# A change to a kernel

A Trainium2 kernel in Tile. Each change is traced through the code before it is run; then its result is given, and at the end why.

## The inputs

From the reference program:

~~~python
D_MODEL = 1024
BATCH = 1
SEQ = 512
DEPTH = 1
CTX_LEN = 256
GRID_W = 64
ROPE_BASE = 10000.0
NORM_EPS = 1e-6
DA_HEADS = 4
DA_QK_DIM = 64
DA_V_DIM = 2 * DA_QK_DIM
DA_WIDTH = DA_HEADS * DA_V_DIM
Q_BLOCK = 128
GLA_HEADS = 4
GLA_K_DIM = 64
GLA_V_DIM = 128
GLA_WIDTH = GLA_HEADS * GLA_V_DIM
GLA_GATE_RANK = 16
GLA_GATE_TAU = 16.0
GLA_CHUNK = 64
MIX_WIDTH = DA_WIDTH + GLA_WIDTH
IN_PROJ_SIZES = (DA_HEADS * 2 * DA_QK_DIM, DA_HEADS * 2 * DA_QK_DIM, DA_WIDTH,
                 GLA_HEADS * GLA_K_DIM, GLA_HEADS * GLA_K_DIM, GLA_WIDTH, GLA_WIDTH,
                 GLA_GATE_RANK, GLA_GATE_RANK)
IN_PROJ_DIM = sum(IN_PROJ_SIZES)
N_GROUPS = 4
EXPERTS_PER_GROUP = 8
N_EXPERTS = N_GROUPS * EXPERTS_PER_GROUP
TOP_K = 2
EXPERT_HIDDEN = 512
DISPATCH_BLOCK = 128
DEPTH_2 = 2
N_BRANCHES = 3
NA_HEADS = 8
NA_HEAD_DIM = 64
NA_WIDTH = NA_HEADS * NA_HEAD_DIM
NA_WIN_H = 8
NA_WIN_W = 16
GM_GROUPS = 4
GM_CHUNK = 128
GM_GROUP_DIM = 128
MLA_HEADS = 8
MLA_Q_RANK = 256
def setup_inputs(seed=0):
    out = dict(first_inputs(seed))
    for name, value in second_inputs(seed + 1).items():
        if name != "x":
            out[name + "_2"] = value
    return out
def setup_inputs(seed=0):
    import zlib
    import numpy as np
    out = dict(_drawn_inputs(seed))
    spreads = {}
    factors = {'norm_mix_g': 7.044,
     'norm_ffn_g': 3.747,
     'da_lambda': 8.0,
     'da_subln_g': 8.0,
     'gla_gate_b': 5.829,
     'gla_norm_g': 8.0,
     'router_group_b': 8.0,
     'router_expert_b': 7.042,
     'final_norm_g': 2.71,
     'ctx_2': 3.259,
     'g_norm1_2': 8.0,
     'g_norm2_2': 4.594,
     'na_q_gain_2': 8.0,
     'na_k_gain_2': 8.0,
     'na_rpb_2': 34.104,
     'gm_ln_g_2': 8.0,
     'gm_ln_b_2': 8.0,
     'gm_b_s_2': 8.0,
     'mla_cq_gain_2': 8.0,
     'mla_ckv_gain_2': 8.0,
     'mla_q_gain_2': 8.0,
     'mla_k_gain_2': 8.0}
    for name, (base, spread) in spreads.items():
        noise = np.random.default_rng([zlib.crc32(name.encode()), seed]).standard_normal(out[name].shape)
        drawn = base * np.exp(spread * noise) if base else spread * noise
        out[name] = jnp.asarray(drawn.astype(out[name].dtype))
    for name, factor in factors.items():
        out[name] = (out[name] * factor).astype(out[name].dtype)
    return out
~~~

## The kernel

This version passes the check below. Parts that the changes do not touch are left out, as marked.

~~~python
import math
from contextlib import ExitStack, nullcontext
import concourse.bass as bass
import concourse.tile as tile
from concourse import mybir
from concourse._compat import with_exitstack
F32 = mybir.dt.float32
F32R = mybir.dt.float32r
I32 = mybir.dt.int32
AF = mybir.ActivationFunctionType
OP = mybir.AluOpType
AX = mybir.AxisListType
P = 128
D = 1024
KD = 8
EPS = 1e-6
NE = 32
CAP = 64
OVF = -(-(1024 - CAP) // CAP)
MAXB = -(-(512 - CAP) // CAP)
NONE = 4096
LAMBDA_INIT = 0.8 - 0.6 * math.exp(-0.3 * 0)
T2, WA, RAW, HL, AT = 35, 14, 4, 6, 9
EARLY = 8
CTX_SPEED = 1.1
MOD_SPEED = 0.4
PRIOR = 30
FIRST = 70.0
JOIN = 75.0
NP = 3
FILL_SPEED = 0.15
PRO_SPEED = 0.3
ROUTE_SPEED = 0.5
class Heap:
    COLS = dict(t2=512, wa=1024, raw=1024, hl=1024, at=768)
    def __init__(self, tc, st, **bufs):
        self.pool = st.enter_context(tc.tile_pool(name="heap", bufs=1))
        self.bufs = bufs
    def get(self, tag, name, dt=F32):
        return self.pool.tile([P, self.COLS[tag]], dt, name=name, tag=tag, bufs=self.bufs[tag])
    def many(self, count, n, name, dt=F32, tag="t2"):
        per = self.COLS[tag] // n
        out = []
        for i in range(0, count, per):
            t = self.get(tag, f"{name}{i}", dt)
            out += [t[:, j * n:(j + 1) * n] for j in range(min(per, count - i))]
        return out
class Stream:
    def __init__(self, gen, speed=1.0, weights=True, prior=None):
        self.gen, self.speed, self.weights, self.prior = gen, speed, weights, prior
        self.t, self.hold, self.done = 0.0, False, False
    def step(self):
        try:
            with self.prior() if self.prior else nullcontext():
                c = next(self.gen)
        except StopIteration:
            self.done, self.hold = True, False
            return 0.0
        self.t += abs(c) / self.speed
        self.hold = c < 0
        return c
def weave(main, back=()):
    every = list(main) + list(back)
    for s in every:
        s.t = 0.0
    while any(not s.done for s in main) or any(s.hold for s in every):
        live = [s for s in every if not s.done]
        held = [s for s in live if s.hold]
        if held:
            live = [s for s in live if s.hold or not s.weights]
        if all(s.done for s in main):
            live = held
        yield abs(min(live, key=lambda v: v.t).step())
def drain(gen):
    for _ in gen:
        pass
def chain(*gens):
    for g in gens:
        yield from g
class Gen:
    def __init__(self, ctx, tc, A, out, parts):
        self.ctx, self.tc, self.nc, self.A, self.out, self.parts = ctx, tc, tc.nc, A, out, parts
        self.cp = ctx.enter_context(tc.tile_pool(name="consts", bufs=1))
        self.sp = ctx.enter_context(tc.tile_pool(name="smalls", bufs=1))
        self.pm = ctx.enter_context(tc.tile_pool(name="psum", bufs=1, space=bass.MemoryType.PSUM))
        self.H = Heap(tc, ctx, t2=T2, wa=WA, raw=RAW, hl=HL, at=AT)
        self.uid, self.carved, self.X, self.place = 0, None, None, self.mm
    def nm(self, s):
        self.uid += 1
        return f"{s}_{self.uid}"
    def mm(self, name="mm"):
        return self.pm.tile([P, 512], F32, name=self.nm(name), tag="mm", bufs=2)
    def tp(self, name="tp"):
        return self.pm.tile([P, 512], F32, name=self.nm(name), tag="tp", bufs=2)
    def dd(self, name="dd"):
        return self.pm.tile([P, 1024], F32, name=self.nm(name), tag="dd", bufs=2)
    def small(self, n, name="s", dt=F32, bufs=4):
        return self.sp.tile([P, n], dt, name=self.nm(name), tag=f"{name}{n}", bufs=bufs)
    def t2(self, name, dt=F32):
        return self.H.get("t2", self.nm(name), dt)
    def wa(self, name, dt=F32):
        return self.H.get("wa", self.nm(name), dt)
    def at(self, name, dt=F32):
        return self.H.get("at", self.nm(name), dt)
    def many(self, count, n, name, dt=F32, tag="t2"):
        return self.H.many(count, n, self.nm(name) + "_", dt, tag)
    def cc(self, n, dt=F32):
        if not self.carved or self.carved[1] + n > 256:
            self.carved = [self.cp.tile([P, 256], F32, name=self.nm("cc")), 0]
        t = self.carved[0][:, self.carved[1]:self.carved[1] + n]
        self.carved[1] += n
        return t if dt == F32 else t.bitcast(dt)
    def load(self, t, src):
        self.nc.sync.dma_start(t, src)
        return t
    def const(self, name, shape=None, dt=F32):
        src = self.A[name]
        n = math.prod((src.shape if shape is None else shape)[1:])
        t = self.cc(n, dt)
        if len(src.shape) == 3:
            t = t.rearrange("p (a b) -> p a b", a=src.shape[1])
        return self.load(t, src)
    def copy_act(self, out, in_, scale=1.0):
        self.nc.scalar.activation(out, in_, AF.Copy, scale=scale)
    def split(self, hi, lo, src):
        self.nc.scalar.activation(hi, src, AF.Copy)
        self.nc.vector.tensor_tensor(lo, src, hi.bitcast(F32), op=OP.subtract)
    def split_gain(self, hi, lo, ps, g):
        self.nc.scalar.activation(hi, ps, AF.Copy, scale=g)
        self.nc.vector.scalar_tensor_tensor(lo, ps, g, hi.bitcast(F32), op0=OP.mult, op1=OP.subtract)
    def load_split(self, src, width):
        out = []
        total = src.shape[-1]
        for o in range(0, total, 1024):
            m = min(1024, total - o)
            raw = self.load(self.H.get("raw", self.nm("wr"))[:, :m], src[:, o:o + m])
            hi, lo = (self.H.get("hl", self.nm("w" + c), F32R)[:, :m] for c in "hl")
            self.split(hi, lo, raw)
            out += [(hi[:, j:j + width], lo[:, j:j + width]) for j in range(0, m, width)]
        return out
    def mm3(self, out, pairs):
        mm, n = self.nc.tensor.matmul, len(pairs)
        for i, ((ah, al), (bh, bl)) in enumerate(pairs):
            mm(out, ah, bh, start=i == 0, stop=False)
            mm(out, ah, bl, start=False, stop=False)
            mm(out, al, bh, start=False, stop=i == n - 1)
    def rows(self, ps, h, t, w):
        sl = slice(t * P, t * P + P)
        self.mm3(ps, [((x[0][:, sl], x[1][:, sl]), y) for x, y in zip(h, w)])
    def colsT(self, ps, w, m, h):
        sl = slice(m * P, m * P + P)
        self.mm3(ps, [((y[0][:, sl], y[1][:, sl]), x) for x, y in zip(h, w)])
    def tr(self, out, in_):
        k = in_.shape[0]
        self.nc.tensor.transpose(out, in_, self.ident[:k, :k])
    def rsqrt(self, ss, cols, inv_n):
        nc = self.nc
        v, y, u = (self.small(cols, "rs", bufs=6) for _ in range(3))
        yi = y.bitcast(I32)
        nc.vector.tensor_scalar(v, ss, inv_n, EPS, op0=OP.mult, op1=OP.add)
        nc.vector.tensor_scalar(yi, v.bitcast(I32), 1, None, op0=OP.logical_shift_right)
        nc.vector.tensor_scalar(yi, yi, -1.0, float(0x5f3759df), op0=OP.mult, op1=OP.add)
        for _ in range(3):
            nc.vector.tensor_tensor(u, y, y, op=OP.mult)
            nc.vector.scalar_tensor_tensor(u, u, -0.5, v, op0=OP.mult, op1=OP.mult)
            nc.vector.scalar_tensor_tensor(y, u, 1.5, y, op0=OP.add, op1=OP.mult)
        return y
    def squares(self, xs, n):
        st = []
        for k, x in enumerate(xs):
            self.stat(st, k, x, n)
        return st
    def stat(self, st, k, x, n):
        nc = self.nc
        sq = self.t2("sq")[:, :n]
        if k % 2:
            nc.vector.tensor_tensor(sq, x, x, op=OP.mult)
        else:
            nc.scalar.activation(sq, x, AF.Square)
        if k in (0, KD - 1):
            st.append(sq)
        else:
            nc.gpsimd.tensor_tensor(st[0], st[0], sq, op=OP.add)
    def rms(self, st, n):
        acc, T = self.tp("ss"), n // P
        for t in range(T):
            for i, sq in enumerate(st):
                self.nc.tensor.matmul(acc[:, t:t + 1], sq[:, t * P:(t + 1) * P], self.ones[:, :1], start=i == 0, stop=i == 1)
        st.clear()
        return self.rsqrt(acc[:, :T], T, 1.0 / D)
    def spread(self, r, n):
        pb = self.tp("rb")
        for t in range(n // P):
            self.tr(pb[:, t * P:(t + 1) * P], r[:, t:t + 1].to_broadcast([P, P]))
        return pb[:, :n]
    def norm_mod(self, xs, a, b, n, out, r=None, each=None):
        nc = self.nc
        if isinstance(r, list):
            r = self.rms(r, n)
            yield 3
        r = self.spread(r, n)
        yield 1
        for k in range(KD):
            t = self.t2("nt")[:, :n]
            nc.vector.scalar_tensor_tensor(t, xs[k], a[:, k:k + 1], r, op0=OP.mult, op1=OP.mult)
            if not isinstance(out[k], tuple):
                nc.scalar.activation(out[k], t, AF.Identity, bias=b[:, k:k + 1])
                each(k)
                yield 0.7
                continue
            hi, lo = out[k]
            nc.scalar.activation(hi, t, AF.Identity, bias=b[:, k:k + 1])
            nc.vector.scalar_tensor_tensor(lo, t, b[:, k:k + 1], hi.bitcast(F32), op0=OP.add, op1=OP.subtract)
            yield 1.3 * n / 512
        return out
    def pairs(self, count, n, name, tag="t2"):
        x = self.many(2 * count, n, name, F32R, tag)
        return [(x[2 * i], x[2 * i + 1]) for i in range(count)]
    def load_x(self, src, n, name, tag="t2"):
        xs = self.many(KD, n, name, tag=tag)
        for k in range(KD):
            self.load(xs[k], src[k])
        return xs
    def silu2(self, out, ps, n=512, rows=P):
        e = self.t2("se")[:rows, :n]
        self.nc.scalar.activation(e, ps, AF.Tanh, scale=0.5)
        self.nc.vector.scalar_tensor_tensor(out, e, 1.0, ps, op0=OP.add, op1=OP.mult)
    def cond(self, cc, name):
        nc = self.nc
        c = self.load(self.small(16, "cc"), cc)
        s = self.cp.tile([P, KD, 32], F32, name=name + "s")
        nc.vector.memset(s, 0.0)
        e = self.small(16, "ce")
        nc.scalar.activation(e, c, AF.Tanh, scale=0.5)
        nc.vector.scalar_tensor_tensor(e, e, 1.0, c, op0=OP.add, op1=OP.mult)
        nc.vector.tensor_scalar(s[:, :, 0:2], e.rearrange("p (k c) -> p k c", c=2), 0.5, None, op0=OP.mult)
        return s
    def mods(self, b, name):
        return self.load(self.cc(48), b), self.cc(96).rearrange("p (j c) -> p j c", c=2)
    def mods_group(self, m, s, w, g, tag, place=None):
        nc = self.nc
        bt, mod = m
        ps = (place or self.mm)("mod")[:, :512]
        for k in range(KD):
            per = self.H.COLS[tag] // 512
            for j in range(4):
                if j % per == 0:
                    wt = self.load(self.H.get(tag, self.nm("wm"))[:, :per * 512], w[g, k][:, j * 512:(j + per) * 512])
                i = j % per
                nc.tensor.matmul(ps[32 * j:32 * j + 32, :], s[:, k, :], wt[:, i * 512:(i + 1) * 512],
                                 start=k == 0, stop=k == KD - 1)
            if k % 2:
                yield 2.5
        sb = self.t2("modr")
        nc.vector.tensor_copy(sb, ps)
        pt = self.tp("modt")
        for q in range(4):
            self.tr(pt[:, q * P:(q + 1) * P], sb[:, q * P:(q + 1) * P])
        nc.vector.tensor_tensor(
            mod[:, g * 16:(g + 1) * 16, :].rearrange("p (j q) c -> p j q c", j=4),
            pt.rearrange("p (q j x) -> p j q x", q=4, j=4)[:, :, :, 0:2],
            bt[:, g * 16:(g + 1) * 16].rearrange("p (j q) -> p j q", j=4)[:, :, :, None].to_broadcast([P, 4, 4, 2]),
            op=OP.add)
        yield 0.5
    def gain1(self, g, mod, sc, c, name):
        t = self.cc(KD)
        self.nc.vector.scalar_tensor_tensor(t, mod[:, sc * 8:sc * 8 + 8, c], 1.0, g, op0=OP.add, op1=OP.mult)
        return t
    def col(self, mod, i, c, name, mul=1.0):
        t = self.cc(KD)
        self.nc.vector.tensor_scalar(t, mod[:, i * 8:i * 8 + 8, c], mul, None, op0=OP.mult)
        return t
    def exps(self, p, s, m, sm):
        self.nc.scalar.activation(p, s, AF.Exp, bias=m, accum_out=sm)
    def run(self):
        nc, tc = self.nc, self.tc
        one, two = "1" in self.parts, "2" in self.parts
        if one:
            xs = self.load_x(self.A["xT"], 512, "xx")
            s0 = self.cond(self.A["cc"], "mod0s")
        self.ident = self.const("c_ident")
        self.ones = self.cc(P)
        nc.vector.memset(self.ones, 1.0)
        dram = self.ctx.enter_context(tc.tile_pool(name="dram", bufs=1, space=bass.MemoryType.DRAM))
        self.xs_dram = [dram.tile([KD, P, 512], F32, name=f"xres{i}") for i in range(3)]
        self.ctx_dram = [dict(kna=dram.tile([4, P, 512], F32, name=f"kna{i}"), vna=dram.tile([2, P, 512], F32, name=f"vna{i}"),
                              kml=dram.tile([8, 96, 512], F32, name=f"kml{i}"), vml=dram.tile([2, P, 512], F32, name=f"vml{i}"))
                         for i in range(2)]
        self.v_dram = [dram.tile([512, 512], F32, name=f"vloc{i}") for i in range(2)]
        self.xctx_dram = dram.tile([KD, P, 256], F32, name="xctx")
        self.Hd = [dram.tile([512, 512], F32, name=f"Hd{c}") for c in range(2)]
        self.Id = dram.tile([1024, 2], I32, name="Id")
        ctx = []
        if two:
            place = lambda n: self.place(n)
            first = Stream(self.mods2(0, "t2", (0,), place))
            def rest():
                while not first.done:
                    yield 1
                yield from self.mods2(0, "t2", (1, 2), place)
            def opening():
                while not first.done:
                    yield first.step()
            later = Stream(rest(), 1.0, False)
            ctx = [Stream(chain(opening(), self.path(0, 256, before=later))), later]
        for s in ctx:
            s.speed = 0.5
        if two and not one:
            self.second_start()
        if one:
            project = self.front(ctx, xs, s0)
        else:
            self.xs_dram[0] = self.A["t_x"]
        if one:
            for gen, speed, held in ((project, PRO_SPEED, True), (self.route(), ROUTE_SPEED, False), (None, 0, 0),
                                     (self.experts(), CTX_SPEED, False), (self.combine(), CTX_SPEED, False)):
                if gen is None:
                    self.branch()
                    continue
                for s in ctx:
                    s.speed = speed
                drain(weave([Stream(gen, 1.0, held, (lambda: tc.high_priority(PRIOR)) if PRIOR and held is not None and speed != CTX_SPEED else None)], ctx))
        if two:
            drain(weave(ctx))
            self.fill = [Stream(self.path(1, 256), FILL_SPEED)]
            drain(self.path(0, 512, lambda: [Stream(self.mods2(1, "raw"), 45.0, False)]))
            drain(self.path(1, 512))
        else:
            xs = self.load_x(self.xs_dram[0], 512, "xo")
            for k in range(KD):
                nc.sync.dma_start(self.out[k], xs[k])
    def front(self, ctx, xs, s0):
        nc, A, tc = self.nc, self.A, self.tc
        W = A["w_in"]
        mod = self.mod0 = self.mods(A["b_ada"], "mod0")
        g1 = self.const("norm_mix_g")
        rx = self.rms(self.squares(xs, 512), 512)
        drain(self.mods_group(mod, s0, A["w_ada"], 0, tag="wa"))
        wl = self.load(self.many(1, 256, "wlr")[0], A["w_lr"])
        cs = self.load_x(A["ctxT"], 256, "cx")
        wlh, wll = self.many(2, 256, "wlrs", F32R)
        self.split(wlh, wll, wl)
        a_l, b_l = self.gain1(g1, mod[1], 1, 0, "a1l"), self.col(mod[1], 0, 0, "b1l")
        a_c, b_c = self.gain1(g1, mod[1], 1, 1, "a1c"), self.col(mod[1], 0, 1, "b1c")
        h, hc = self.pairs(KD, 512, "h", "wa"), self.pairs(KD, 256, "hc", "wa")
        norm = self.norm_mod(xs, a_l, b_l, 512, h, rx)
        for _ in range(NP):
            next(norm)
        rc = self.squares(cs, 256)
        drain(norm)
        del xs
        src = [(h, t) for t in range(4)] + [(hc, t) for t in range(2)]
        keys = self.load_split(W[0], 256)
        w2 = self.load(self.t2("gw2")[:33], A["gla_w2"])
        gcon = [self.load(self.t2(f"c_gla{i}"), A["c_gla"][i]) for i in range(2)]
        Mf, Mb = gcon[0][:, :130], gcon[0][:, 130:260]
        Ms = gcon[1][:, :128], gcon[1][:, 128:256]
        mk = gcon[1][:, 256:384].bitcast(I32), gcon[1][:, 384:512].bitcast(I32)
        GK = self.many(6, 256, "gk")
        GV = [self.t2("gv") for _ in range(6)]
        G = [self.t2("g") for _ in range(6)]
        def row_tiles(chunk, out, col, w=None):
            w = w or self.load_split(W[chunk], 256)
            for i, (hh, t) in enumerate(src):
                ps = self.mm()
                self.rows(ps[:, :256], hh, t, w)
                if i % 2:
                    nc.vector.tensor_copy(out[i][:, col:col + 256], ps[:, :256])
                else:
                    self.copy_act(out[i][:, col:col + 256], ps[:, :256])
                yield 2.6 if i == 5 else -2.6
        es, room = [], self.dd("lr")
        def low_rank(hh, n, base):
            ps = room[:32, base * P:base * P + n]
            self.mm3(ps, [((wlh[:, k * 32:(k + 1) * 32], wll[:, k * 32:(k + 1) * 32]), hh[k]) for k in range(KD)])
            lr = self.t2("lr")
            nc.vector.memset(lr[32:33, :n], 1.0)
            nc.vector.tensor_copy(lr[:32, :n], ps)
            for t in range(n // P):
                z = self.tp("z")
                nc.tensor.matmul(z, lr[:33, t * P:(t + 1) * P], w2, start=True, stop=True)
                if t % 2 == 0:
                    es.append(self.wa("ge"))
                nc.scalar.activation(es[-1][:, t % 2 * 512:t % 2 * 512 + 512], z, AF.Abs)
                nc.vector.tensor_scalar(G[base + t], z, 0.0, None, op0=OP.min)
        low_rank(h, 512, 0)
        keys = row_tiles(0, GK, 0, keys)
        for _ in range(4):
# ... lines 389 to 397 left out
        for e in es:
            nc.scalar.activation(e, e, AF.Ln, bias=1.0)
        for i, g in enumerate(G):
            nc.vector.tensor_tensor(g, g, es[i // 2][:, i % 2 * 512:i % 2 * 512 + 512], op=OP.subtract)
        es.clear()
# ... lines 403 to 419 left out
        def gla():
            S, El, St = {0: None, 1: None}, {}, {}
            def kv_step(d, i):
                ps = self.tp("ke")
                nc.tensor.matmul(ps[:, :256], Ms[d], G[i][:, d * 256:(d + 1) * 256], start=True, stop=True)
                ke = self.t2("kee")[:, :256]
                nc.scalar.activation(ke, ps[:, :256], AF.Exp)
                nc.vector.tensor_tensor(ke, ke, GK[i], op=OP.mult)
                ps = self.tp("kv")
                for t in range(2):
                    for a in range(2):
                        o = t * P + a * 64
                        nc.tensor.matmul(ps[a * 64:a * 64 + 64, t * P:(t + 1) * P], ke[:, o:o + 64],
                                         GV[i][:, (2 * t + a) * P:(2 * t + a + 1) * P], start=True, stop=True)
                new = self.t2("S")[:, :256]
                if S[d] is None:
# ... lines 436 to 441 left out
            for d in range(2):
                ps = self.tp("el")
                for i in range(6):
                    for t in range(2):
                        nc.tensor.matmul(ps[:, i * 4 + t * 2:i * 4 + t * 2 + 2], G[i][:, d * 256 + t * P:d * 256 + (t + 1) * P],
                                         (Mf, Mb)[d][:, 128:130], start=True, stop=True)
                e = self.small(24, "el", bufs=2)
                nc.scalar.activation(e, ps[:, :24], AF.Exp)
# ... lines 450 to 458 left out
            for c in range(4):
                for d in range(2):
                    i = (c, 3 - c)[d]
                    st = sts[4 * d + i]
                    for t in range(2):
                        nc.vector.tensor_scalar(st[:, t * P:(t + 1) * P], S[d][:, t * P:(t + 1) * P], St[d, i][:, t:t + 1], None, op0=OP.mult)
                    St[d, i] = st
                    if c < 3:
                        kv_step(d, i)
# ... lines 468 to 471 left out
            for i in range(4):
                qd = []
                for d in range(2):
                    ps = self.tp("gb")
                    for t in range(2):
                        nc.tensor.matmul(ps[:, t * P:(t + 1) * P], G[i][:, d * 256 + t * P:d * 256 + (t + 1) * P], (Mf, Mb)[d][:, :P], start=True, stop=True)
                    q = self.t2("gqd")
                    nc.scalar.activation(q[:, :256], ps[:, :256], AF.Exp)
# ... lines 480 to 486 left out
                for d in range(2):
                    for a in range(2):
                        ps = self.tp("gs")
                        sl = slice(a * 64, a * 64 + 64)
                        for t in range(2):
                            nc.tensor.matmul(ps[:, t * P:(t + 1) * P], qd[d][sl, 256 + t * P:256 + (t + 1) * P], qd[d][sl, t * P:(t + 1) * P],
                                             start=True, stop=True)
                        nc.vector.copy_predicated(z[d].rearrange("p (t a i) -> p a t i", t=2, a=2)[:, a],
                                                  mk[d][:, None, :].to_broadcast([P, 2, P]),
# ... lines 496 to 498 left out
                for hd in range(4):
# ... lines 500 to 502 left out
                    for d in range(2):
                        nc.tensor.matmul(o, z[d][:, hd * P:(hd + 1) * P], GV[i][:, hd * P:(hd + 1) * P], start=d == 0, stop=False)
                    for d in range(2):
                        nc.tensor.matmul(o, qd[d][sl, t * P:(t + 1) * P], St[d, i][sl, t * P:(t + 1) * P], start=False, stop=d == 1)
                og[i] = self.t2("og")
                for a in range(2):
# ... lines 509 to 511 left out
        V = [None] * 6
        def dv():
            for i in range(6):
                V[i] = self.t2("dv")
            for c in range(2):
                yield from row_tiles(6 + c, V, c * 256)
        gr = [None] * 4
        def gates():
            for i in range(4):
                gr[i] = self.t2("gr")
            for c in range(2):
                w = self.load_split(W[4 + c], 256)
                for t in range(4):
                    ps = self.mm()
                    self.rows(ps[:, :256], h, t, w)
                    self.silu2(gr[t][:, c * 256:(c + 1) * 256], ps[:, :256], 256)
                    yield 2.6 if t == 3 else -2.6
# ... lines 529 to 540 left out
        QK = {}
        def qk(hd):
# ... lines 543 to 545 left out
            for m, hl in ((0, q), (1, k)):
# ... lines 547 to 551 left out
                pr = self.mm()
                nc.tensor.matmul(pr, rot, x, start=True, stop=True)
                t1 = self.t2("ry")
                nc.vector.tensor_tensor(t1, pr, sin, op=OP.mult)
# ... lines 556 to 565 left out
        def attend(hd):
            q, k, kc = QK.pop(hd)
            for t in range(4):
# ... lines 569 to 571 left out
                for m in range(2):
# ... lines 573 to 577 left out
                    mx = self.small(1, "mx", bufs=8)
                    nc.vector.tensor_reduce(mx, s[:, :768], axis=AX.X, op=OP.max, negate=True)
                    p.append(self.at("p"))
                    self.exps(p[m], s[:, :768], mx, sm[:, m:m + 1])
# ... lines 582 to 588 left out
                for kt in range(6):
                    nc.tensor.matmul(po[:, :P], pt[:, kt * P:(kt + 1) * P], V[kt][:, hd * P:(hd + 1) * P], start=kt == 0, stop=kt == 5)
                self.copy_act(oa[t][:, hd * P:(hd + 1) * P], po[:, :P], scale=r[:, 0:1])
                yield 1.8
# ... lines 593 to 595 left out
        def head_norm(o, mul=None):
            ss = self.small(16, "hss", bufs=2)[:, :4 * len(o)]
            for t in range(len(o)):
                sq = self.t2("sq")
                nc.scalar.activation(sq, o[t], AF.Square)
                nc.vector.tensor_reduce(ss[:, 4 * t:4 * t + 4], sq.rearrange("p (h c) -> p h c", h=4), axis=AX.X, op=OP.add)
            r = self.rsqrt(ss, 4 * len(o), 1.0 / 128)
            for t in range(len(o)):
                x = o[t].rearrange("p (h c) -> p h c", h=4)
                nc.vector.tensor_tensor(x, x, r[:, 4 * t:4 * t + 4][:, :, None].to_broadcast([P, 4, P]), op=OP.mult)
                if mul:
                    nc.vector.tensor_tensor(o[t], o[t], mul[t], op=OP.mult)
        def turn(o, out, g):
            for j in range(4):
                ps = self.tp("mt")
                for t in range(4):
                    self.tr(ps[:, t * P:(t + 1) * P], o[t][:, j * P:(j + 1) * P])
                self.split_gain(*out[j], ps, g)
        def gate_norm():
            head_norm(og, gr)
            yield 0.5
# ... lines 617 to 625 left out
        def project():
# ... lines 627 to 629 left out
            X = self.X = self.load_x(A["xT"], 512, "xr", "wa")
# ... lines 631 to 646 left out
    def transpose_p(self, p, nt, pt=None):
        pt = self.at("pt") if pt is None else pt
        half = (nt + 1) // 2 if nt > 4 else nt
        for i, a in enumerate(range(0, nt, half)):
            ps = self.tp()
            for j in range(half):
                self.tr(ps[:, j * P:(j + 1) * P], p[:, (a + j) * P:(a + j + 1) * P])
            if i % 2 == 0:
                self.copy_act(pt[:, a * P:(a + half) * P], ps[:, :half * P])
            else:
                self.nc.vector.tensor_copy(pt[:, a * P:(a + half) * P], ps[:, :half * P])
        return pt
    def route(self):
# ... lines 660 to 663 left out
        X = self.X
# ... lines 665 to 674 left out
        def ct(shape, name):
            n = math.prod(shape)
            t = arena[:, used[0]:used[0] + n]
            used[0] += n
            if len(shape) == 2:
                t = t.rearrange("p (a b) -> p a b", a=shape[0])
            return t
        lg = ct([4, 36], "lg")
        ps = self.mm("lgT")
        yield from self.norm_mod(X, a2, b2, 512, h2, self.ss, lambda k: nc.tensor.matmul(
            ps[:36], wr[:, k, :], h2[k], start=k == 0, stop=k == KD - 1))
        lT = self.at("lgT")[:, :512]
# ... lines 687 to 702 left out
        def argmax(val, n, rev, name):
            mx, ix, oh = ct([4], name + "m"), ct([4], name + "i"), ct([4, n], name + "o")
            nc.vector.tensor_reduce(mx, val, axis=AX.X, op=OP.max)
            tt(oh, val, b3(mx, n), op=OP.is_ge)
            tt(oh, oh, rev[:, None, :].to_broadcast([P, 4, n]), op=OP.mult)
            nc.vector.tensor_reduce(ix, oh, axis=AX.X, op=OP.max)
            tt(oh, rev[:, None, :].to_broadcast([P, 4, n]), b3(ix, n), op=OP.is_equal)
            ts(ix, ix, -1.0, float(n), op0=OP.mult, op1=OP.add)
            return mx, ix, oh
# ... lines 712 to 738 left out
        eid = self.cc(8).rearrange("p (j t) -> p j t", j=2)
        for j, i in enumerate((i1, i2)):
            nc.vector.scalar_tensor_tensor(eid[:, j], gi, 8.0, i, op0=OP.mult, op1=OP.add)
        oh = self.at("oh")[:, :256].rearrange("p (j t e) -> p j t e", j=2, t=4)
# ... lines 743 to 750 left out
        flat = lambda ap: ap.rearrange("p t e -> p (t e)")
        nc.tensor.matmul(ps[:, :128], tri, flat(ob), start=True, stop=False, skip_group_check=True)
        nc.tensor.matmul(ps[:, 32:160], self.ones, flat(pre), start=False, stop=True, skip_group_check=True)
        half, epair = ct([2, 4], "half"), ct([2, 4], "epair")
        ts(half, eid, float(NE // 2), 512.0, op0=OP.is_ge, op1=OP.mult)
# ... lines 756 to 758 left out
        tt(at_pair, io32[:, None, :16].to_broadcast([P, 8, 16]),
           epair.rearrange("p j t -> p (j t)")[:, :, None].to_broadcast([P, 8, 16]), op=OP.is_equal)
        for c, x in enumerate((rowids, wt.rearrange("p j t -> p (j t)"))):
            tt(mine[:, :, :, c], at_pair, x[:, :, None].to_broadcast([P, 8, 16]), op=OP.mult)
        yield 4
# ... lines 764 to 770 left out
        for j in range(2):
            tt(at_row[:, 4 * j:4 * j + 4], slots[:, None, :].to_broadcast([P, 4, P]), b3(place[:, j], P), op=OP.is_equal)
            for i in range(4 * j, 4 * j + 4):
                nc.tensor.matmul(pi, at_row[:, i], mine[:, i].rearrange("p e c -> p (e c)"), start=i == 0, stop=i == 7)
        self.ids, self.toks, self.wts = self.cc(16, I32), self.cc(16), self.cc(16)
        pi = pi.rearrange("p (e c) -> p e c", c=2)
# ... lines 777 to 790 left out
    def branch(self):
        nc, tc = self.nc, self.tc
        n_over, *rest = self.over
        pcol = self.const("c_pcol")
        self.wq = []
        for _ in range(EARLY):
            self.next_weights()
        nov = nc.values_load(n_over[0:1, 0:1], min_val=0, max_val=OVF)
        with tc.If(nov > 0):
            self.further_blocks(nov, pcol, *rest)
    def next_weights(self):
        if not hasattr(self, "worder"):
            self.worder = iter([(m, pr + NE // 2 * e, q) for pr in range(NE // 2) for m in ("gate", "up", "down") for q in range(4) for e in range(2)])
        m, e, q = next(self.worder)
        w = self.load(self.wa("we"), self.A["expert_w_" + m][e, q])
        self.wq.append([w[:, :512], w[:, 512:]])
    def weights(self):
        if not self.wq:
            self.next_weights()
        return self.wq.pop(0)
    def fetch_rows(self, out, c, ids):
        self.nc.gpsimd.memset(out, 0.0)
        self.nc.gpsimd.indirect_dma_start(out=out, out_offset=None, in_=self.Hd[c][:, :],
                                          in_offset=bass.IndirectOffsetOnAxis(ap=ids, axis=0), bounds_check=511, oob_is_err=False)
    def add_rows(self, py, tok, wt, hl, n=P, stat=None):
# ... lines 816 to 818 left out
        for c in range(2):
            hi, lo = hl(c)
            self.split_gain(hi, lo, py[:n, c * 512:(c + 1) * 512], wt)
            for j in range(4):
                m = 4 * c + j
                ps = self.mm("yT")
                for i, x in enumerate((hi, lo)):
                    nc.tensor.matmul(ps, x[:, j * P:(j + 1) * P], oh, start=i == 0, stop=i == 1)
                nc.vector.scalar_tensor_tensor(self.X[m], ps, self.gt2[:, m:m + 1], self.X[m], op0=OP.mult, op1=OP.add)
                if stat is not None:
                    self.stat(stat, m, self.X[m], 512)
    def experts(self):
        nc = self.nc
        def fetch(pr):
            xb = [self.at("xb") for _ in range(2)]
            for q in range(2):
                self.fetch_rows(xb[q][:, :512], q, self.ids[:, pr:pr + 1])
            return xb
        def turn(xb):
            xT = [self.at("xT") for _ in range(2)]
            for q in range(2):
                ps = self.tp("xt")
                for j in range(4):
                    self.tr(ps[:, j * P:(j + 1) * P], xb[q][:, j * P:(j + 1) * P])
                self.copy_act(xT[q][:, :512], ps)
            return xT
        self.ss = []
        nxt = turn(fetch(0))
        for pr in range(NE // 2):
# ... lines 848 to 851 left out
            for m in range(2):
                for q in range(4):
                    w = [self.weights() for _ in range(2)]
                    for kk in range(2):
                        k = q * 2 + kk
                        for e in range(2):
                            o = k % 4 * P + 64 * e
                            nc.tensor.matmul(gu[64 * e:64 * e + 64, m * 512:m * 512 + 512], xT[k // 4][:, o:o + 64],
                                             w[e][kk], start=k == 0, stop=k == KD - 1)
                yield 4.2
# ... lines 862 to 873 left out
            for f in range(4):
                w = [self.weights() for _ in range(2)]
                for c in range(2):
                    for e in range(2):
                        nc.tensor.matmul(py[64 * e:64 * e + 64, c * 512:c * 512 + 512], hT[:, f * P + 64 * e:f * P + 64 * e + 64],
                                         w[e][c], start=f == 0, stop=f == 3)
            yield 4.2
# ... lines 881 to 883 left out
    def combine(self):
        nc, X, ss = self.nc, self.X, self.ss
        gf = self.const("final_norm_g")
        r = self.spread(self.rms(ss, 512), 512)
        yield 8
        ss = []
        for m in range(KD):
            nc.vector.scalar_tensor_tensor(X[m], X[m], gf[:, m:m + 1], r, op0=OP.mult, op1=OP.mult)
            nc.gpsimd.dma_start(self.xs_dram[0][m], X[m])
            self.stat(ss, m, X[m], 512)
            yield 1.5
        self.ss = ss
    def further_blocks(self, nov, pcol, nb, eid, rank, wt, io32):
# ... lines 897 to 900 left out
        def cc(n, dt=F32):
            t = room[:, used[0]:used[0] + n]
            used[0] += n
            return t if dt == F32 else t.bitcast(dt)
# ... lines 905 to 940 left out
        with tc.For_i(0, nov, 1):
# ... lines 942 to 949 left out
            def fetch(out, src, index, n=P):
                nc.gpsimd.indirect_dma_start(out=out, out_offset=None, in_=src,
                                             in_offset=bass.IndirectOffsetOnAxis(ap=index[:n, :1], axis=0))
# ... lines 953 to 959 left out
            gu = self.dd("ogu")
            for m, nm in enumerate(("gate", "up")):
                for q in range(4):
                    w = ws[q]
                    fetch(w, A["expert_w_" + nm].rearrange("e h p f -> (e h p) f"), iw[q])
                    for kk in range(2):
                        k = 2 * q + kk
                        nc.tensor.matmul(gu[:CAP, m * 512:m * 512 + 512], xT[:, k * CAP:(k + 1) * CAP], w[:, kk * 512:(kk + 1) * 512],
                                         start=k == 0, stop=k == KD - 1)
            nc.scalar.activation(hT[:CAP], gu[:CAP, :512], AF.Tanh, scale=0.5)
# ... lines 970 to 976 left out
            for k in range(4):
                w = ws[k]
                fetch(w, A["expert_w_down"].rearrange("e h p f -> (e h p) f"), iw[k])
                for c in range(2):
                    nc.tensor.matmul(py[:CAP, c * 512:c * 512 + 512], hT[:, k * CAP:(k + 1) * CAP], w[:, c * 512:(c + 1) * 512],
                                     start=k == 0, stop=k == 3)
            nc.vector.tensor_copy(tok[:CAP], ids[:CAP, 0:1])
            self.add_rows(py, tok[:CAP], ids[:CAP, 1:2].bitcast(F32),
                          lambda c: [x[:CAP] for x in rows[2 * c:2 * c + 2]], CAP)
    def second_start(self):
        A = self.A
        self.rope_c, self.rope_s = self.const("c_rc"), self.const("c_rs")
        self.s2 = self.cond(A["cc2"], "mod2s")
        self.mod2 = [self.mods(A["b_mod"][L], f"mod2{L}") for L in range(2)]
    def mods2(self, L, tag, groups=range(3), place=None):
        for g in groups:
            yield from self.mods_group(self.mod2[L], self.s2, self.A["w_mod"][L], g, tag, place)
    def gains(self, L, c, half):
        mod, pre = self.mod2[L][1], f"{L}{c}"
        gn = self.load(self.cc(KD), self.A[f"g_norm{half}_{L}"])
        if half == 1:
            return dict(a1=self.gain1(gn, mod, 1, c, "a1" + pre), b1=self.col(mod, 0, c, "b1" + pre))
        return dict(g1=self.col(mod, 2, c, "g1" + pre, 0.5), a2=self.gain1(gn, mod, 4, c, "a2" + pre),
                    b2=self.col(mod, 3, c, "b2" + pre), g2=self.col(mod, 5, c, "g2" + pre))
    def path(self, L, n, side=None, before=None):
        nc, A = self.nc, self.A
        T = n // P
# ... lines 1004 to 1007 left out
        W = A["w_in2"][L]
# ... lines 1009 to 1014 left out
        else:
            X = self.load_x(src, n, "x2", "t2" if lat else "at")
# ... lines 1017 to 1027 left out
        def row_tiles(chunk, evac, cols=256):
            w = self.load_split(W[chunk], 256)
            for t in range(T):
                ps = self.mm()
                self.rows(ps[:, :cols], h, t, [(x[:, :cols], y[:, :cols]) for x, y in w])
                evac(t, ps[:, :cols])
                yield 2.6 if t == T - 1 else -2.6
        def heads64(c0, name):
# ... lines 1036 to 1039 left out
            for t in range(T):
                sq = self.t2("sq")
                nc.scalar.activation(sq, raw[t], AF.Square)
                nc.vector.tensor_reduce(ss[:, t * 8:(t + 1) * 8], sq.rearrange("p (h c) -> p h c", h=8), axis=AX.X, op=OP.add)
            r = self.rsqrt(ss, T * 8, 1.0 / 64)
            for t in range(T):
# ... lines 1046 to 1048 left out
        def column(src, name, mul=1.0):
            g = self.load(self.cc(1), src)
            if mul != 1.0:
                nc.vector.tensor_scalar(g, g, mul, None, op0=OP.mult)
            return g
        def turned(raw, j, rows=P, width=P):
            ps = self.tp("tq")
            for t in range(T):
                self.tr(ps[:rows, t * P:(t + 1) * P], raw[t][:, j * width:j * width + rows])
            return ps[:rows, :n]
        raw = yield from heads64(0, "k")
        g = column(A["na_k_gain"][L], "gk")
        if lat:
            K = self.pairs(4, 512, "nk", "wa")
# ... lines 1063 to 1068 left out
        else:
            K = Kc = self.pairs(4, 256, "nk")
# ... lines 1071 to 1077 left out
        V = [self.t2("nv") for _ in range(T)]
# ... lines 1079 to 1084 left out
        else:
# ... lines 1086 to 1091 left out
            def values(b):
                if not vc:
                    vc.extend(nc.gpsimd.dma_start(x, d["vna"][t]) and x for t, x in enumerate([self.t2("nvc") for _ in range(2)]))
                w0 = (0, 1, 3, 4)[b] * 64
                vw = [self.t2("nvw") for _ in range(2)]
                for i in range(2):
                    nc.gpsimd.dma_start(vw[i], vd[w0 + i * P:w0 + i * P + P, :])
                return vw + vc
# ... lines 1100 to 1106 left out
        Q = self.pairs(4, n, "nq")
# ... lines 1108 to 1118 left out
        y_gm = yield from self.gating(L, n, h, W, row_tiles)
        acc = self.many(KD, n, "acc")
        y_na = self.pairs(4, n, "yna")
        low = []
        def first():
            yield from self.merge(L, n, h, W, 1, y_gm, acc)
            y_gm.clear()
            low.extend((yield from lows()))
        def near():
            nxt = values(0)
            for b in range(T):
                v = nxt
                if b < T - 1:
                    nxt = values(b + 1)
                yield from self.neighbours(L, n, b, Q, K, Kc, v, y_na)
            Q.clear(), K.clear(), Kc.clear()
        def joined():
            yield from self.merge(L, n, h, W, 0, y_na, acc)
            y_na.clear()
        def parts():
            hl = self.pairs(4, n, "yh")
            for j in range(4):
                self.split(*hl[j], y_ml[j])
            y_ml.clear()
            return hl
# ... lines 1144 to 1147 left out
        low.clear()
        yield from self.merge(L, n, h, W, 2, parts, acc)
        del h
        mg = self.pairs(8, n, "mg")
        for k in range(8):
            self.split(*mg[k], acc[k])
        del acc
        if before:
            yield from before.gen
        m.update(self.gains(L, 0 if lat else 1, 2))
        X = self.load_x(src, n, "xr")
# ... lines 1159 to 1205 left out
    def neighbours(self, L, n, b, Q, K, Kc, v, y):
        nc, A = self.nc, self.A
        T, lat = n // P, n == 512
        nk = 512 if lat else 256
        w0 = (0, 1, 3, 4)[b]
        for j in range(4):
# ... lines 1212 to 1226 left out
            if lat:
                nc.vector.tensor_tensor(s2[:, :, :256], s2[:, :, :256], bias.rearrange("p (a x) -> p a x", a=2), op=OP.add)
                nc.vector.tensor_reduce(mx, s2, axis=AX.X, op=OP.max, negate=True)
                pp = [self.at("p")[:, :nk] for _ in range(2)]
            else:
                pq = self.t2("p")
                pp = [pq[:, :256], pq[:, 256:]]
            for a in range(2):
                s = s2[:, a] if lat else s2[a]
                if not lat:
                    nc.vector.tensor_reduce(mx[:, a:a + 1], s, axis=AX.X, op=OP.max, negate=True)
                self.exps(pp[a], s, mx[:, a:a + 1], sm[:, a:a + 1])
            r = self.small(2, "nr", bufs=8)
# ... lines 1240 to 1254 left out
    def weigh(self, y, pts, v, hd):
        yp = self.tp("yp")
        for kt in range(len(v)):
            for a in range(2):
                self.nc.tensor.matmul(yp[64 * a:64 * a + 64, :P], v[kt][:, (hd + a) * 64:(hd + a) * 64 + 64], pts[a][:, kt * P:(kt + 1) * P],
                                      start=kt == 0, stop=kt == len(v) - 1)
        if isinstance(y, tuple):
            hi, lo = y
            src = yp[:, :P].rearrange("p (r c) -> p r c", r=8) if len(hi.shape) == 3 else yp[:, :P]
            self.split(hi, lo, src)
        else:
            self.copy_act(y, yp[:, :P])
    def latents(self, L, n, h, row_tiles, column, kv_only):
        nc, A = self.nc, self.A
        T = n // P
# ... lines 1270 to 1288 left out
        for t in range(T):
            for j, (o, w) in enumerate(((0, 128), (128, 32), (160, 256))[:2 if kv_only else 3]):
                sq = self.t2("sq")[:, :w]
                nc.scalar.activation(sq, raw[t][:, o:o + w], AF.Square, accum_out=ss[:, 3 * t + j:3 * t + j + 1])
            tt(kr[:, t], raw[t][:, 128:160], gk[:, 64:], op=OP.mult)
        yield 1
# ... lines 1295 to 1328 left out
    def latent_attention(self, L, n, low, column, y):
        nc, A = self.nc, self.A
        T, lat = n // P, n == 512
# ... lines 1332 to 1336 left out
        def rms(R, w, more=None):
            ss = self.small(T * 4, "mss")
            for t in range(T):
                sq = self.t2("sq")[:, :384].rearrange("p (h c) -> p h c", h=4)
                nc.scalar.activation(sq[:, :, :w], R[t][:, :384].rearrange("p (h c) -> p h c", h=4)[:, :, :w], AF.Square)
                nc.vector.tensor_reduce(ss[:, t * 4:(t + 1) * 4], sq[:, :, :w], axis=AX.X, op=OP.add)
            s3 = ss.rearrange("p (t h) -> p t h", h=4)
            if more is not None:
                tt(s3, s3, more[:, :, None].to_broadcast([P, T, 4]), op=OP.add)
            return self.rsqrt(ss, T * 4, 1.0 / 96).rearrange("p (t h) -> p t h", h=4)
        for half in range(2):
            wkv = self.load_split(A["mla_w_ukv"][L, half], 512)
            KQ = [self.at("mkq") if lat else self.t2("mkr") for _ in range(T)]
            KR, VR = [x[:, :384] for x in KQ], self.many(T, 256, "mvr")
# ... lines 1351 to 1374 left out
            if not kv_only:
                wq = self.load_split(A["mla_w_uq"][L, half], 384)
                QR = [KQ[t][:, 384:] if lat else self.t2("mqr") for t in range(T)]
# ... lines 1378 to 1401 left out
            for pr in range(2):
# ... lines 1403 to 1431 left out
                for t in range(T if qk else 0):
                    pts = []
                    for q, k, kc in qk:
# ... lines 1435 to 1444 left out
                        mx, sm, r = (self.small(1, x, bufs=8) for x in ("mx", "sm", "mr"))
                        nc.vector.tensor_reduce(mx, s, axis=AX.X, op=OP.max, negate=True)
                        self.exps(p, s, mx, sm)
                        nc.vector.reciprocal(r, sm)
# ... lines 1449 to 1453 left out
    def gating(self, L, n, h, W, row_tiles):
        nc, A = self.nc, self.A
        T = n // P
# ... lines 1457 to 1460 left out
            def evac(t, ps):
                nc.scalar.activation(gv[t][:, c * 256:(c + 1) * 256], ps, AF.Gelu, accum_out=sums[:, c * T + t:c * T + t + 1])
# ... lines 1463 to 1466 left out
        for t in range(T):
            sq = self.t2("sq")
            nc.scalar.activation(sq, gv[t], AF.Square, bias=mu[:, t:t + 1], accum_out=va[:, t:t + 1])
        rs = self.rsqrt(va, T, 1.0 / 512)
        for t in range(T):
# ... lines 1472 to 1483 left out
        for g in range(4):
            ps = self.tp("gs")
            for t in range(T):
                nc.tensor.matmul(ps[:, t * P:(t + 1) * P], gv[t][:, g * P:(g + 1) * P], ws[:, g * P:(g + 1) * P], start=True, stop=True)
            x = self.t2("gx")[:, :n]
            nc.vector.tensor_tensor(x.rearrange("p (t c) -> p t c", t=T), ps[:, :n].rearrange("p (t c) -> p t c", t=T),
# ... lines 1490 to 1493 left out
        return y
    def merge(self, L, n, h, W, b, y, acc):
        nc, A = self.nc, self.A
        wo = A[("na_w_o", "gm_w_o", "mla_w_o")[b]][L]
        for c in range(4):
# ... lines 1499 to 1509 left out
            for j in range(2):
                i = 2 * c + j
                ps = self.mm("pp")
                self.colsT(ps[:, :n], w, j, y)
                o = acc[i] if b == 1 else th[j]
                nc.vector.scalar_tensor_tensor(o, th[j], 1.0, ps[:, :n], op0=OP.add, op1=OP.mult)
                if b != 1:
                    nc.gpsimd.tensor_tensor(acc[i], acc[i], th[j], op=OP.add)
                yield (2.6 if j else -2.6) * n / 512
@with_exitstack
def kernel_body(ctx: ExitStack, tc: tile.TileContext, A, out, parts="12"):
    Gen(ctx, tc, A, out, parts).run()
def layout(inp):
    import numpy as np
    f = np.float32
    A = {}
    ca = np.ascontiguousarray
    x = {k: np.asarray(v) for k, v in inp.items()}
    def tiles(v):
        return ca(v.reshape(-1, P).T)
    def chunks(w, cols):
        k, n = w.shape
        return ca(w.reshape(k // P, P, n // cols, cols).transpose(2, 1, 0, 3).reshape(n // cols, P, -1))
    def xT(v):
        return ca(v.T.reshape(KD, P, -1))
    def modw(w):
        return ca(w.reshape(KD, P, 3, 2048).transpose(2, 0, 1, 3))
# ... lines 1537 to 1572 left out
    for n in ("na_q_gain", "na_k_gain"):
        A[n] = ca(np.tile(x[n + "_2"], (1, 2))[:, :, None])
# ... lines 1575 to 1594 left out
    for n in ("mla_q", "mla_k"):
        gn = x[n + "_gain_2"]
        A[n + "_gain"] = ca(np.broadcast_to(gn[:, None], (2, P, 96)))
        col = np.ones((2, P, 1), f)
        col[:, :64, 0] = gn[:, :64]
        A[n + "_gcol"] = col
# ... lines 1601 to 1617 left out
    def table(nf):
        inv = np.power(f(10000.0), -np.arange(nf, dtype=f) / f(nf)).astype(f)
        ang = (pos[:, :, None] * inv).astype(f)
        return np.cos(ang).astype(f), np.sin(ang).astype(f)
# ... lines 1622 to 1625 left out
    cosT, sinT = np.tile(cosT, (2, 1)), np.tile(sinT, (2, 1))
# ... lines 1627 to 1645 left out
def kernel(**inputs):
# ... lines 1647 to 1652 left out
    for name, a in layout(inputs).items():
        arrays[f"in_{name}_dram"] = a
        args[name] = nc.dram_tensor(f"in_{name}_dram", a.shape, mybir.dt.from_np(a.dtype), kind="ExternalInput").ap()
    out = nc.dram_tensor("out_0_dram", (KD, P, 512), F32, kind="ExternalOutput").ap()
# ... lines 1657 to 1662 left out
~~~

## The check

Each version is built for the chip and then run in the instruction-level simulator with its race detector on. The run must end, and the outputs must be finite and agree with the reference within bounds. A version can fail by a data race, a semaphore race, a deadlock, NaN or inf, wrong values, a read of memory that it has not written, or a refusal by the build. The simulator fills memory that was never written with NaN and refuses most reads of bytes that still belong to an earlier tile. Tile gives a tile its slot at its first write; tiles of one tag take their slots in the order in which the code first writes them, while other ready work may be reordered; a deadlock over slots is found when the kernel is built. The race detector takes semaphore waits and drains, with what follows from them, as order. Queue order serves between TensorE's matmuls and transposes, except in the row-tile case below; on another engine it does not order a compute instruction's write after an earlier compute instruction's read, whatever the distance. It also counts as data races, when nothing orders them, two engines on one PSUM bank and 32-partition quadrant, reads included; two matmuls from different row tiles of one tiling mode into one bank and quadrant; and two Pool instructions in which different Q7 cores both read or both write the same 16 partitions, the cores being counted from each operand's start partition. A wait on an engine's compute instruction covers its earlier compute instructions. Most reads of SBUF or PSUM bytes last written under another tensor's name are refused, padding included.

## Change 1, to the kernel above

~~~diff
--- before.py
+++ after.py
@@ -183,9 +183,10 @@
             nc.gpsimd.tensor_tensor(st[0], st[0], sq, op=OP.add)
     def rms(self, st, n):
         acc, T = self.tp("ss"), n // P
-        for t in range(T):
-            for i, sq in enumerate(st):
-                self.nc.tensor.matmul(acc[:, t:t + 1], sq[:, t * P:(t + 1) * P], self.ones[:, :1], start=i == 0, stop=i == 1)
+        for i, sq in enumerate(st):
+            for t in range(T):
+                self.nc.tensor.matmul(acc[:, t:t + 1], sq[:, t * P:(t + 1) * P], self.ones[:, :1], start=i + t == 0, stop=i == 1,
+                                      skip_group_check=True)
         st.clear()
         return self.rsqrt(acc[:, :T], T, 1.0 / D)
     def spread(self, r, n):
~~~

### Trace

1. The diff has one hunk, in `rms`. The loop nest turns from t-outer, i-inner into i-outer, t-inner. `start` changes from `i == 0` to `i + t == 0`, `stop=i == 1` stays, and `skip_group_check=True` is added. It touches the PSUM tile `acc` (tag "tp", `[P, 512]` F32, bufs=2), the two square tiles in `st` and the constant `self.ones`. No pool tag, shape or slice changes.

2. How many entries has `st`? `stat` has `if k in (0, KD - 1): st.append(sq)`, and otherwise adds into `st[0]` on Pool. With k running 0..7, entries are appended at k=0 and k=7, so i takes 0 and 1. `squares` and `combine` both walk all eight, and the call in `add_rows` uses m = 4c+j, which is 0..7. `stop=i == 1` therefore still falls on the last i.

3. Flags run by hand for n=512, T=4. Python reads `i + t == 0` as `(i + t) == 0`.
   - i=0, t=0: start True, column 0.
   - i=0, t=1, 2, 3: start False, columns 1, 2, 3.
   - i=1, t=0..3: start False, stop True, columns 0..3.
   For n=256, T=2, there are four matmuls of the same form. There is exactly one start per tile.

4. What does that one start clear? The stationary operand `sq[:, t * P:(t + 1) * P]` is 128 columns wide, so the output covers 128 partitions, which is all four quadrants. The Trainium skill's PSUM page says that a first matmul clears the written bits of the whole 2 KiB bank on the quadrants it writes. The tile is 512 × 4 = 2048 bytes, one bank, so no other live tile shares it. After the first matmul the bit of column 0 is set and all others are clear.

5. Do columns 1..3 pick up stale data from the slot's earlier tenant? At i=0, t=1 the bit of column 1 is clear, so that matmul overwrites and sets it, and likewise for columns 2 and 3. At i=1 all four bits are set and every matmul adds. Column t ends as the ones-product of `st[0]` plus that of `st[1]`, the same sum as before, added in the same order. The skill names this idiom: start only on the first matmul issued there, with groups on disjoint columns. Single columns t:t+1 are disjoint.

6. Was the older order safer? In the old nest, the start for t=1 cleared the bit of column 0 only after column 0 was complete. With i outermost, keeping `start=i == 0` would still be safe only while no start followed an i=1 add. The new form has no second start, so no bit is lost part-way.

7. Could a start=False matmul run ahead of the starting one? Then its bit would be cleared later and its i=1 partner would overwrite. All i=0 matmuls need the same operands, `st[0]` after its last Pool add and `self.ones`. The tile gets its slot at its first write in code order, which is i=0, t=0. Two TensorE instructions on one bank of one tensor keep queue order, and matmuls complete in program order. An i=1 matmul on column t overlaps the i=0 one there, so it follows it. If i=1, t=0 moved before i=0, t=1, nothing would change, since neither clears bits.

8. Are there engine conflicts on the bank? All writers are TensorE with K=128, one row tile. The reader is `self.rsqrt(acc[:, :T], T, 1.0 / D)`, whose first Vector op reads `acc[:, :T]`. It overlaps every written column and so waits on all of the matmuls. Only columns 0..T-1 are read, and each was written at i=0, so no unwritten byte is read.

9. Does the builder accept the flags? `route` already issues `ps[:, :128]` with start=True, stop=False and `ps[:, 32:160]` with start=False, stop=True, both with `skip_group_check=True`. Columns 128..159 there begin on clear bits, just as columns 1..3 do here. The keyword is thus known, and the check that might object to a group begun without start is switched off on every matmul of the nest.

10. Could the slots deadlock? One "tp" tile per call remains, first written at the same place. The release of the tiles in `st` still follows the last use. The matmul count is unchanged at 2T, and no wait is removed.

11. Nothing found fails. The riskiest access is i=0, t=1 with start False on a reused bank. The line `start=i + t == 0` closes it, because the first matmul clears the bits of the whole bank before it. The forecast is a pass with the same sums.

Verdict before the run: it passes the check (chance of passing: 95 in 100).

### Result

The version passed the check.

## Why change 1 passed

A near version produced NaN or inf:

~~~text
NonfiniteError: gs_290_1733 has 500 nonfinite elements, 1.52587890625%
~~~

From that version to this one:

~~~diff
--- before.py
+++ after.py
@@ -186,5 +186,5 @@
         for i, sq in enumerate(st):
             for t in range(T):
-                self.nc.tensor.matmul(acc[:, t:t + 1], sq[:, t * P:(t + 1) * P], self.ones[:, :1], start=i == 0, stop=i == 1,
+                self.nc.tensor.matmul(acc[:, t:t + 1], sq[:, t * P:(t + 1) * P], self.ones[:, :1], start=i + t == 0, stop=i == 1,
                                       skip_group_check=True)
         st.clear()
~~~

The break could most easily come in the written bits of `acc`. With i outermost, all T columns are open partial sums of one bank while the i=0 pass runs. The PSUM skill page gives the deciding rule: a start clears the bits, not the data, of the whole 2 KiB bank on the quadrants written, and a matmul without it adds where the bit is set and overwrites where it is clear. `start=i + t == 0` starts once, so columns 1 to 3 overwrite on clear bits and the i=1 pass adds to all four.

The near version had `start=i == 0`. For T=4, the starts at t=1, 2 and 3 clear the bits of the earlier columns, so at i=1 columns 0 to 2 are overwritten with the `st[1]` product alone and only column 3 holds the full sum. `st[0]` holds the squares of k=0 to 6, so most of the sum is lost and `rsqrt` returns too large a scale for those tokens.

The message names only a later tile, `gs_290_1733`: 500 nonfinite of 32768, which is 128 × 256. Likely it is the `self.tp("gs")` of `gla`, fed by exponentials of inflated inputs; the message does not show that path.

On a chip. No chip run of this version is shown, and a pass in the simulator leaves that open.

The trace in hindsight. Steps 4 and 5 decided it: one start clears the whole bank, then overwrite at i=0 and add at i=1. Step 6 is false where it says that keeping `start=i == 0` "would still be safe only while no start followed an i=1 add". In that order no start follows an i=1 add, and the near version still failed: the starts at t=1 to 3 clear bits set at i=0, so three of four columns lose the `st[0]` term. Step 2 leans on callers partly left out. The result settles the doubt of step 9 over the group check, and those of steps 7 and 10 over order and slots.

To carry over. When a loop swap leaves several column groups of one PSUM bank open at once, check that only the first matmul in that bank and quadrant carries the start flag, since each later start makes the other open groups overwrite their partial sums.
